# A change to a kernel

A Trainium2 kernel in raw Bass. Each change is traced through the code before it is run; then its result is given, and at the end why.

## The inputs

From the reference program:

~~~python
D_MODEL = 4096
BATCH = 1
SEQ = 256
DEPTH = 1
HEAD_DIM = 128
Q_BLOCK = 128
SUPER_LEN = 1024
ROPE_THETA = 10000.0
NORM_EPS = 1e-6
SB_HEADS = 4
DSA_HEADS = 4
DSA_KV_HEADS = 1
DSA_IDX_HEADS = 4
DSA_IDX_DIM = 64
DSA_TOPK = 256
NSA_HEADS = 4
NSA_KV_HEADS = 1
NSA_CMP_LEN = 32
NSA_CMP_STRIDE = 16
NSA_SLC_LEN = 32
NSA_N_SEL = 8
NSA_WINDOW = 512
NSA_FORCED_SCORE = 1e4
DIL_PATTERNS = ((128, 1), (512, 4), (2048, 16))
DIL_GROUPS = len(DIL_PATTERNS)
DIL_HEADS_PER_GROUP = 2
DIL_MAX_WINDOW = max(w for w, _ in DIL_PATTERNS)
N_BRANCHES = 4
GATE_RANK = 256
PEER_HEADS = 8
PEER_N_KEYS = 64
PEER_EXPERTS = PEER_N_KEYS ** 2
PEER_KEY_DIM = 128
PEER_TOPK = 16
SB_W = SB_HEADS * HEAD_DIM
DSA_Q_W = DSA_HEADS * HEAD_DIM
DSA_KV_W = DSA_KV_HEADS * HEAD_DIM
DSA_IQ_W = DSA_IDX_HEADS * DSA_IDX_DIM
NSA_Q_W = NSA_HEADS * HEAD_DIM
NSA_KV_W = NSA_KV_HEADS * HEAD_DIM
DIL_Q_W = DIL_GROUPS * DIL_HEADS_PER_GROUP * HEAD_DIM
DIL_KV_W = DIL_HEADS_PER_GROUP * HEAD_DIM
def setup_inputs(seed: int = 0) -> dict:
    key = jax.random.key(seed)
    ks = jax.random.split(key, 16)
    def nrm(k, shape, scale):
        return jax.random.normal(k, shape, jnp.float32) * scale
    return {
        'x': nrm(ks[0], (BATCH, SEQ, D_MODEL), 1.0),
        'norm_mix': 1.0 + nrm(ks[1], (DEPTH, D_MODEL), 0.02),
        'w_in': nrm(ks[2], (DEPTH, D_MODEL, IN_WIDTH), D_MODEL ** -0.5),
        'qk_gain': 1.0 + nrm(ks[3], (DEPTH, N_QK_GAINS, HEAD_DIM), 0.02),
        'nsa_pe': nrm(ks[4], (DEPTH, 2, NSA_CMP_LEN, HEAD_DIM), 0.1),
        'nsa_w1': nrm(ks[5], (DEPTH, 2, NSA_CMP_LEN, HEAD_DIM, HEAD_DIM), (NSA_CMP_LEN * HEAD_DIM) ** -0.5),
        'nsa_w2': nrm(ks[6], (DEPTH, 2, HEAD_DIM, HEAD_DIM), HEAD_DIM ** -0.5),
        'gate_down': nrm(ks[7], (DEPTH, D_MODEL, GATE_RANK), D_MODEL ** -0.5),
        'gate_up': nrm(ks[8], (DEPTH, N_BRANCHES, GATE_RANK, D_MODEL), GATE_RANK ** -0.5),
        'w_branch': nrm(ks[9], (DEPTH, BRANCH_WIDTH, D_MODEL), SB_W ** -0.5),
        'w_out': nrm(ks[10], (DEPTH, D_MODEL, D_MODEL), D_MODEL ** -0.5),
        'norm_ffn': 1.0 + nrm(ks[11], (DEPTH, D_MODEL), 0.02),
        'peer_wq': nrm(ks[12], (DEPTH, D_MODEL, PEER_HEADS * PEER_KEY_DIM), D_MODEL ** -0.5),
        'peer_subkeys': nrm(ks[13], (DEPTH, PEER_HEADS, 2, PEER_N_KEYS, PEER_KEY_DIM // 2), (PEER_KEY_DIM // 2) ** -0.5),
        'peer_u': nrm(ks[14], (DEPTH, PEER_EXPERTS, D_MODEL), D_MODEL ** -0.5),
        'peer_v': nrm(ks[15], (DEPTH, PEER_EXPERTS, D_MODEL), (PEER_HEADS * PEER_TOPK) ** -0.5),
    }
def setup_inputs(seed=0):
    import zlib
    import numpy as np
    out = dict(_drawn_inputs(seed))
    spreads = {}
    factors = {'norm_mix': 3.2, 'qk_gain': 8.0, 'nsa_pe': 3.708, 'norm_ffn': 23.199}
    for name, (base, spread) in spreads.items():
        noise = np.random.default_rng([zlib.crc32(name.encode()), seed]).standard_normal(out[name].shape)
        drawn = base * np.exp(spread * noise) if base else spread * noise
        out[name] = __import__('jax').numpy.asarray(drawn.astype(out[name].dtype))
    for name, factor in factors.items():
        out[name] = (out[name] * factor).astype(out[name].dtype)
    return out
~~~

## The kernel

This version passes the check below. Parts that the changes do not touch are left out, as marked.

~~~python
from dataclasses import dataclass
import numpy as np
import concourse.bass as bass
from concourse import mybir
F32 = mybir.dt.float32
F32R = mybir.dt.float32r
BF16 = mybir.dt.bfloat16
U32 = mybir.dt.uint32
ALU = mybir.AluOpType
ACT = mybir.ActivationFunctionType
AX = mybir.AxisListType.X
P = 128
S = 256
NT = S // P
D = 4096
# ... lines 16 to 43 left out
RING = 4
LEAD = RING - 1
CPG = KT // 2
GRP = D // 512
MERGE = ("b", "c", "d", "a")
MIX_K = {"b": 4, "c": 4, "d": 2, "a": 4}
CH_MIX = NG1 * CPG
MIX_CH, _c = {}, CH_MIX
# ... lines 52 to 54 left out
CH_OUT = _c
CH_WQ = CH_OUT + GRP * CPG
CH_U = CH_WQ + 2 * CPG
CH_V = CH_U + GRP * CPG
CH_END = CH_V + GRP * CPG
GN_MIX = NG1
GN_OUT = GN_MIX + 2 * 4 * GRP
GN_WQ = GN_OUT + GRP
GN_U = GN_WQ + 2
GN_V = GN_U + GRP
# ... lines 65 to 71 stand in the diff
    at: int
# ... lines 73 to 89 stand in the diff
    return CH_OUT + (2 * pair.order + i) * CPG + kp
NCMP = (S - 32) // 16 + 1
PH, PK = 8, 16
KB = 1024
NX2 = 24
HOT = 8
ROUNDS = S // HOT
B_READY, C_READY, D_READY, A_READY = 51, 83, 131, 179
NORM_AT = {"b": 52, "c": 91, "d": 132}
NORM_STEP = {"b": 1, "c": 2, "d": 2}
TURNS = [(52, 0, "i", (0,)), (53, 1, "i", (1,)), (54, 2, "i", (2,)),
# ... lines 101 to 104 left out
Z_TURN = 152
# ... lines 106 to 126 left out
UNITS = 4
# ... lines 128 to 152 left out
def build(nc, io):
# ... lines 154 to 189 left out
    def over(name, shape, col):
        first = PJ0 + col * 4 // 512 * 512
# ... lines 192 to 275 left out
    h_rows = at("h_rows", [P, NT, D], F32, PJ0)
    s_raw = at("s_raw", [P, 4, NF, P], F32, PJ0 + 32 * KB)
    s_hi = at("s_hi", [P, 4, NF, P], F32R, MG0)
# ... lines 279 to 304 left out
    acc = nc.alloc_psum_tensor("acc", [P, 2, NT, 512], F32)
# ... lines 306 to 309 left out
    hi_ready, lo_ready, chunk_used = sems("hi_ready", "lo_ready", "chunk_used")
    warm_ready, zero_ready = sems("warm_ready", "zero_ready")
    bank_free = sems("bank_free0", "bank_free1")
# ... lines 313 to 340 left out
    act_blocked, act_stored, act_moved = sems("act_blocked", "act_stored", "act_moved")
# ... lines 342 to 345 left out
    s_made, s_hi_done, s_lo_done = sems("s_made", "s_hi_done", "s_lo_done")
    t_made, t_hi_done, t_lo_done, t_used = sems("t_made", "t_hi_done", "t_lo_done", "t_used")
    half_done, pure_free, block_free, last_stored = sems("half_done", "pure_free", "block_free", "last_stored")
    left_done, = sems("left_done")
    gates_hi = nc.alloc_semaphore("gates_hi")
    h_stored, h_loaded, gates_put = sems("h_stored", "h_loaded", "gates_put")
    hot_c_ready, hot_q_ready, scattered = sems("hot_c_ready", "hot_q_ready", "scattered")
    wmat_ready, wmat_hi, wmat_lo = sems("wmat_ready", "wmat_hi", "wmat_lo")
# ... lines 354 to 358 left out
            instruction.then_inc(own, 1)
            eng.wait_ge(own, count[0])
        return then
# ... lines 362 to 372 stand in the diff
        return [(out_s_hi[g][:, i, q, :], out_s_lo[g][:, i, q, :]) for i in range(4)]
    def tile_rows(h):
        return slice(h * P, (h + 1) * P)
# ... lines 376 to 387 left out
    def evacuated(eng, group):
        eng.wait_ge(bank_free[group % 2], group // 2 + 1)
        if group:
            eng.wait_ge(bank_free[(group - 1) % 2], (group - 1) // 2 + 1)
# ... lines 392 to 402 left out
    MIX_STORE = {mix_end("a", n) + LEAD + 5 + i: (n, (2 * i, 2 * i + 1)) for n in range(GRP) for i in range(2)}
    MIX_LOAD = {mix_end("a", n) + LEAD + 8: n for n in range(GRP)}
# ... lines 405 to 418 left out
    with nc.Block() as block:
        @block.sync
        def _(sp):
            def load(src, slot, width, used_by=None):
                if used_by is not None:
                    sp.wait_ge(lo_ready, used_by)
                sp.dma_start(w_raw[:, slot, 0:width], src).then_inc(raw_loaded[slot], 16)
            def load_xt(c):
                sp.dma_start(xt_raw[:, 2 * c:2 * c + 2, :], io["xt"][:, 2 * c:2 * c + 2, :]).then_inc(xt_loaded[c], 16)
# ... lines 428 to 433 left out
            def load_in(chunk, g, slot, used_by=None):
                if used_by is not None:
                    sp.wait_ge(lo_ready, used_by)
# ... lines 437 to 448 left out
            for c in range(CPG, 3 * CPG):
                load_in(c, c // CPG, c % RING, c - RING + 1)
                if 0 <= c - CPG - CONST_AT < len(constants):
                    name, t, loaded = constants[c - CPG - CONST_AT]
                    sp.dma_start(t[:], io[name]).then_inc(loaded, 16)
            for g in range(3, NG1):
# ... lines 455 to 457 left out
                if g == 6:
                    sp.wait_ge(cmp_hidden, 4)
                    sp.dma_start(dil[:], io["dil"]).then_inc(dil_loaded, 16)
            def stream(first, last):
                with sp.Fori((first - CH_MIX) // RING, (last - CH_MIX) // RING) as g:
                    for c in range(RING):
                        load(io["stream"][bass.ds(g * RING + c, 1)].rearrange("a p n -> (a p) n"), c, 1024,
                             g * RING + (CH_MIX + c - RING + 1))
            def mix_store(n, parts):
                sp.wait_ge(mix_blocked, n + 1)
                if n >= 2:
                    sp.wait_ge(mix_moved[n % 2], 16 * (n // 2))
                for a in parts:
                    sp.dma_start(mix_d[n % 2][:, :, a].rearrange("b i x -> i b x"), mix_blk[n % 2][32 * a:32 * a + 32])\
                        .then_inc(mix_stored[n % 2], 16)
            def mix_load(n):
                sp.wait_ge(mix_stored[n % 2], 64 * (n // 2 + 1))
                if n >= 2:
                    sp.wait_ge(xt_lo_done, KT + 2 * (n - 1))
                sp.dma_start(mix_t[n % 2][:].rearrange("p a q k h j -> p (a q k h j)"),
                             mix_d[n % 2].rearrange("b i a x -> (b i) (a x)")).then_inc(mix_moved[n % 2], 16)
            first, last = min(MIX_STORE) // RING * RING, -(-(max(MIX_LOAD) + 1) // RING) * RING
            stream(CH_MIX, first)
            last = max(last, OUT_PLAIN)
            for s in range(first, last):
                load(io["stream"][source(s) - CH_MIX], s % RING, 1024, s - RING + 1)
                if s in MIX_STORE:
# ... lines 485 to 491 stand in the diff
                    load(io["stream"][bass.ds(m * (2 * CPG) + place, 1)].rearrange("a p n -> (a p) n"), c % RING, 1024,
# ... lines 493 to 499 stand in the diff
        @block.tensor
        def _(pe):
            def products(parity, chunk, slot, lhs, k0, width, first, last):
                wh = [w_hi[:, slot, j * width:(j + 1) * width] for j in range(2)]
                wl = [w_lo[:, slot, j * width:(j + 1) * width] for j in range(2)]
                o = [acc[:, parity, h, 0:width] for h in range(NT)]
                pe.wait_ge(hi_ready, chunk + 1)
                for j in range(2):
                    for h in range(NT):
                        pe.matmul(o[h], lhs(k0 + j, h)[0], wh[j], start=first and j == 0, stop=False)
                for j in range(2):
                    for h in range(NT):
                        pe.matmul(o[h], lhs(k0 + j, h)[1], wh[j], start=False, stop=False)
                pe.wait_ge(lo_ready, chunk + 1)
                for j in range(2):
                    for h in range(NT):
                        mm = pe.matmul(o[h], lhs(k0 + j, h)[0], wl[j], start=False, stop=last and j == 1)
                mm.then_inc(chunk_used, 1)
# ... lines 518 to 539 left out
            def branch_products(chunk, slot, lhs, k0, first, last, before):
# ... lines 541 to 543 left out
                for h in range(NT):
                    if first and h == 0 and before:
                        pe.wait_ge(term_half, before)
# ... lines 547 to 560 left out
            def xt(k, h):
# ... lines 562 to 568 left out
            def bank(parity, uses):
                if not (isinstance(uses, int) and uses == 0):
                    pe.wait_ge(bank_free[parity], uses)
            def turn(n):
# ... lines 573 to 580 left out
                else:
                    pe.wait_ge(heads_ready, "bcd".index(br) * NT + NT)
                before = [m for m in range(n) if TURNS[m][1] == b]
                if before:
                    pe.wait_ge(turned_copied, before[-1] + 1)
# ... lines 586 to 600 left out
            def turn_z():
                last = max(n for n, t in enumerate(TURNS) if t[0] < Z_TURN)
                pe.wait_ge(turned_copied, last + 1)
# ... lines 604 to 768 left out
            def between(s):
                for n, t in enumerate(TURNS):
                    if t[0] == s:
                        turn(n)
                if s == Z_TURN:
                    turn_z()
                if s in INDEX_AT:
                    index_scores(INDEX_AT.index(s))
                if s in CMP_HID:
                    cmp_hidden_part(CMP_HID.index(s))
                if s == CMP_OUT:
                    cmp_second()
                if s == CMP_OUT + 6:
                    cmp_turn()
                for i, at_slot in enumerate(PASS_AT):
                    if s == at_slot:
                        scores(i)
                    if s == at_slot + 5:
                        turn_probs(i)
                    if s == at_slot + 7:
                        weigh_values(i)
                if s in STICK_Z:
                    stick_z_scores(STICK_Z.index(s))
                if s in STICK_SUM:
                    stick_cumulate(STICK_SUM.index(s))
                if s in STICK_V:
                    stick_values(STICK_V.index(s))
                for n in range(4):
                    if s == CH_WQ + CPG * (n // 2 + 1) + TURN_Q + n % 2:
                        turn_queries(n)
                for n in range(2):
                    if s == CH_WQ + CPG * (n + 1) + SCORE_K:
                        score_keys(n)
                if s == PICKS_TURN:
                    turn_picks()
                if s in ROUND_AT:
                    scatter(ROUND_AT[s])
# ... lines 806 to 815 left out
            for s in range(CH_MIX, CH_OUT):
                b, n, j = mix_place(s)
                before = MERGE.index(b) * GRP + n
# ... lines 819 to 836 left out
            def wait_block(pair, i, h):
                if pair.order > 2:
                    pe.wait_ge(block_free, 4 * (pair.order - 3) + 2 * i + h + 1)
                elif h == 0:
                    bank(pair_bank(pair, i), group_number(pair, i) // 2)
            def fast_products(pair, kp):
                n, a = fast_count(pair, kp), place(pair, kp, 0)
                first, last, opens = kp == pair.fast[0], kp == pair.fast[-1], kp == 0
# ... lines 845 to 848 left out
                def from_t():
                    for d in range(2):
                        pe.wait_ge(t_hi_done, 2 * n + d + 1)
                        pe.wait_ge(t_lo_done, 2 * n + d + 1)
                        if d == 0:
                            thrice(side[:, 1, :], s_tile[0], t, 0, first, last)
                            thrice(side[:, 3, :], s_tile[2], t, 1, first, last)
                        else:
                            thrice(side[:, 2, :], s_tile[1], t, 2, first, last)
                of_ring = ((side[:, 0, :], xt(2 * kp, 0), wa, 0, first), (c11, xt(2 * kp + 1, 0), wa, 1, opens),
# ... lines 859 to 866 left out
                def by_lo(i):
                    o, x, w, j, start = of_ring[i]
                    pe.wait_ge(lo_ready, a + 1 + i // 2)
                    mm = pe.matmul(o, x[0], w[1][j], start=False, stop=last and i == 0)
                    if i:
# ... lines 872 to 878 stand in the diff
                if first:
                    pe.wait_ge(s_lo_done, 12 if pair.order >= 2 else 8)
                by_hi(0)
# ... lines 882 to 891 left out
                thrice(c21, xt(2 * kp + 1, 1), t, 3, opens, False).then_inc(t_used, 1)
            def last_products(slot, kp):
                for side_n in range(2):
                    cols = slice(side_n * 256, side_n * 256 + 256)
                    o = side[:, side_n, 0:256]
                    for j in range(2):
                        wh, wl = (w[:, slot, j * 512:(j + 1) * 512][:, cols] for w in (w_hi, w_lo))
                        xh, xl = xt(2 * kp + j, 1)
# ... lines 900 to 905 left out
            def plain_products(pair, kp, i):
                s = place(pair, kp, i)
                slot, last, opened = s % RING, kp == CPG - 1, pair.fast[0] == 0
# ... lines 909 to 914 stand in the diff
                    products(pair_bank(pair, i), s, slot, xt, 2 * kp, 512, kp == 0, False)
                    return
                pe.wait_ge(hi_ready, s + 1)
                for h in range(NT):
                    if kp == 1 and h == 1:
                        wait_block(pair, 1, 1)
                    if s == CH_END - 1 and h == 1:
                        pe.wait_ge(pure_free, pair.order + 1)
# ... lines 923 to 925 left out
                    for p in range(2):
                        for j in range(2):
                            pe.matmul(o, xt(2 * kp + j, h)[p], w[0][j],
# ... lines 929 to 931 left out
                    for j in range(2):
                        stop = last or (s == CH_END - 3 and h == 1)
                        mm = pe.matmul(o, xt(2 * kp + j, h)[0], w[1][j], start=False, stop=stop and j == 1)
                    if last and h == 0:
                        mm.then_inc(half_done, 1)
                mm.then_inc(chunk_used, 1)
            def pair_products(pair):
                for s in range(pair.at, pair.at + 2 * CPG):
                    kp, i = placed(pair, s)
                    if kp not in pair.fast:
# ... lines 942 to 944 left out
            for pair in OUT_PAIRS:
                pair_products(pair)
            for s in range(OUT_PLAIN, CH_V):
                g, c = (s - CH_OUT) // CPG, (s - CH_OUT) % CPG
                gn = GN_OUT + g
                if c == 0:
                    bank(gn % 2, gn // 2)
                if g == GRP:
# ... lines 953 to 971 stand in the diff
        def _(act):
            then = chain(act, act_chain)
            act.dma_start(g_mix[:], io["g_mix"]).then_inc(g_mix_loaded, 16)
            nc.scalar.preload_act_table(ACT.Sigmoid)
            def hi(chunk, slot, width, m4):
                act.wait_ge(raw_loaded[slot], raw_parts(m4) * 16)
                if not (isinstance(chunk, int) and chunk < RING):
                    act.wait_ge(chunk_used, chunk - (RING - 1))
                nc.scalar.activation(w_hi[:, slot, 0:width], w_raw[:, slot, 0:width], ACT.Copy).then_inc(hi_ready, 1)
            def squares(i, ms):
                h, half = i // 2, slice((i % 2) * 2048, (i % 2) * 2048 + 2048)
                if ms is ms_x:
# ... lines 984 to 992 left out
            def evacuate_in(g):
# ... lines 994 to 1002 left out
                e.then_inc(bank_free[g % 2], 1)
            def copy_turned(n):
# ... lines 1005 to 1008 left out
                nc.scalar.activation(flat(feat[br][:, blocks[0]:blocks[-1] + 1, :]), side[:, b, 0:len(blocks) * S],
                                     ACT.Copy).then_inc(turned_copied, 1)
# ... lines 1011 to 1028 left out
            def cmp_first(k):
# ... lines 1030 to 1033 left out
                nc.scalar.activation(flat(cmp_pc[k % 8][:, 0]), flat(cmp_raw[part]), ACT.Copy).then_inc(cmp_p1, 1)
# ... lines 1035 to 1090 left out
            def gates(s, b, n):
                before = MERGE.index(b) * GRP + n
                act.wait_ge(chunk_used, s - LEAD + 1)
                if before >= 2:
                    act.wait_ge(gate_used, before - 1)
                for h in range(NT):
                    e = nc.scalar.activation(gate[:, n % 2, h, :], acc[:, 1, h, :], ACT.Sigmoid)
                e.then_inc(bank_free[1], 1)
            def mix_hi(n):
                act.wait_ge(mix_moved[n % 2], 16 * (n // 2 + 1))
                for j in range(2):
                    k = 4 * n + 2 * j
                    nc.scalar.activation(
                        xt_hi[:, k:k + 2, :].rearrange("p k (h a j) -> p k h a j", h=NT, a=4),
                        mix_t[n % 2][:, :, j].rearrange("p a k h j -> p k h a j"), ACT.Copy).then_inc(xt_hi_done, 1)
# ... lines 1106 to 1149 left out
            def queries(n):
# ... lines 1151 to 1156 left out
                e.then_inc(bank_free[gn % 2], 1)
# ... lines 1158 to 1161 left out
            def copy_keys(n):
                act.wait_ge(key_scores, n + 1)
                for h in range(NT):
                    nc.scalar.activation(key_s[:, h, 4 * n:4 * n + 4].rearrange("p r i c -> p i r c"),
                                         side[:, 2 * n:2 * n + 2, h * S:(h + 1) * S]
                                         .rearrange("p i (r c) -> p i r c", c=64), ACT.Copy).then_inc(act_copied, 1)
# ... lines 1168 to 1171 left out
            def put_act(g):
                act.wait_ge(chunk_used, CH_U + (g + 1) * CPG)
# ... lines 1174 to 1179 left out
                e.then_inc(bank_free[(GN_U + g) % 2], 1)
# ... lines 1181 to 1186 left out
            def wmat_hi_part(q):
                act.wait_ge(wmat_ready, q + 1)
                nc.scalar.activation(flat(xt_hi[:, 2 * q:2 * q + 2, :]), flat(wmat[:, 2 * q:2 * q + 2, :]), ACT.Copy)\
                    .then_inc(wmat_hi, 1)
            def between(s):
                for half in range(2):
                    if s - half in ROWS_AT:
# ... lines 1194 to 1196 left out
                        act.dma_start(rows[:, i // 2, part], io["x"][:, i // 2, part]).then_inc(rows_loaded[i], 16)
# ... lines 1198 to 1226 left out
                if s in STICK_ABS:
                    stick_scale(STICK_ABS.index(s))
                if s in STICK_EXPS:
                    stick_exps(STICK_EXPS.index(s))
                if s in STICK_EXP:
                    stick_soft_exp(STICK_EXP.index(s))
                if s in STICK_LN:
                    stick_soft_ln(STICK_LN.index(s))
                if s in STICK_HI:
                    stick_out_hi(STICK_HI.index(s))
# ... lines 1237 to 1240 left out
                for n in range(2):
                    if s == CH_WQ + CPG * (n + 1) + LEAD:
                        queries(n)
                    if s == CH_WQ + CPG * (n + 1) + COPY_K:
                        copy_keys(n)
                for n in range(4):
                    if s == CH_WQ + CPG * (n // 2 + 1) + COPY_Q + n % 2:
                        copy_queries(n)
                if s >= CH_U + CPG and (s - CH_U) % CPG == LEAD:
                    put_act((s - CH_U) // CPG - 1)
                for ends, take, bring in ((ROW_END, rows_out, rows_in), (ACT_END, act_out, act_in)):
                    for n, end in ends.items():
                        if s - end in MOVE_OUT:
                            i = MOVE_OUT.index(s - end)
                            take(n, (2 * i, 2 * i + 1))
                        if s - end == MOVE_IN:
                            bring(n)
                for g in range(2):
                    if s == CH_OUT + OUT_S_AT[g] + 3:
# ... lines 1260 to 1264 left out
                if s == SOFTMAX_AT + 1:
                    picks_exps()
                if s - LEAD - 1 in ROUND_AT:
# ... lines 1268 to 1273 stand in the diff
                if n:
                    act.wait_ge(t_used, n)
                for d in range(2):
                    act.wait_ge(t_made, 2 * n + d + 1)
                    nc.scalar.activation(flat(hi_tile[:, d]), flat(raw[:, d]), ACT.Copy).then_inc(t_hi_done, 1)
            def hi_half(chunk, slot):
# ... lines 1280 to 1298 stand in the diff
                    t_hi_part(pair, kp)
# ... lines 1300 to 1314 stand in the diff
                    if kp in pair.fast:
                        hi_half(s + 1, (s + 1) % RING)
                        t_hi_part(pair, kp)
                    else:
                        hi(s + 1, (s + 1) % RING, 1024, (s + 1) // RING)
        @block.vector
        def _(dve):
# ... lines 1322 to 1497 left out
            def stick_mask(u):
                dve.wait_ge(stick_soft, u + 1)
                dve.wait_ge(stick_loaded, 48)
                sp = heads2(stick_l[u])
                then(nc.vector.scalar_tensor_tensor(out=sp, in0=heads2(stick_z[u]), scalar=0.0, in1=sp,
                                                    op0=ALU.max, op1=ALU.add))
                nc.vector.tensor_tensor(sp, sp, strict2, ALU.mult).then_inc(stick_masked, 1)
# ... lines 1505 to 1520 left out
            def merge(s, b, n):
                before = MERGE.index(b) * GRP + n
                if before == 0:
                    dve.wait_ge(pv_done, len(PASSES))
                dve.wait_ge(bank_free[1], GN_MIX // 2 + before + 1)
                for h in range(NT):
                    if h == 0:
                        dve.wait_ge(branch_half, before + 1)
                    else:
                        dve.wait_ge(chunk_used, s - LEAD + 1)
                    dst = rows[:, h, n * 512:(n + 1) * 512] if b == MERGE[0] else gate[:, n % 2, h, :]
                    nc.vector.tensor_tensor(dst, acc[:, 0, h, :], gate[:, n % 2, h, :], ALU.mult)\
                        .then_inc(term_half if h == 0 else bank_free[0], 1)
                dve.wait_ge(bank_free[0], (GN_MIX + 1) // 2 + before + 1)
# ... lines 1535 to 1553 left out
            def mix_lo(n):
                for j in range(2):
                    k = 4 * n + 2 * j
                    dve.wait_ge(xt_hi_done, KT + 2 * n + j + 1)
                    out, hi = (x[:, k:k + 2, :].rearrange("p k (h a j) -> p k h a j", h=NT, a=4) for x in (xt_lo, xt_hi))
                    nc.vector.tensor_tensor(out, mix_t[n % 2][:, :, j].rearrange("p a k h j -> p k h a j"),
                                            hi.bitcast(F32), ALU.subtract).then_inc(xt_lo_done, 1)
            def h_lo(q):
                dve.wait_ge(xt_hi_done, KT + q + 1)
                k = 2 * (q - KT // 2)
                for j in range(2):
                    for h in range(NT):
                        hi, lo_ = (by_block(x)[:, h] for x in h_tile(k + j))
# ... lines 1567 to 1576 left out
            def block_act(n):
                gn = GN_U + n
                dve.wait_ge(bank_free[gn % 2], gn // 2 + 1)
# ... lines 1580 to 1583 left out
            def add_rows(g, ch0, parity, rows=rows):
                dve.wait_ge(chunk_used, g * CPG + (ch0 + CPG))
                for h in range(NT):
                    dst = rows[:, h, bass.ds(g * 512, 512)]
                    e = nc.vector.tensor_tensor(dst, acc[:, parity, h, :], dst, ALU.add)
                e.then_inc(bank_free[parity], 1)
# ... lines 1590 to 1634 left out
            def place_pairs(h, r0):
                place = pair_i[:, h, r0:r0 + UNITS, :]
# ... lines 1637 to 1738 left out
            def weigh_act(q):
# ... lines 1740 to 1743 left out
                nc.vector.tensor_tensor(w, w, act_t[:, q].rearrange("p a k h j -> p k h a j"), ALU.mult)\
                    .then_inc(wmat_ready, 1)
            def wmat_lo_part(q):
                dve.wait_ge(wmat_hi, q + 1)
                if q == 4:
                    dve.wait_ge(chunk_used, CH_V)
                if q == 12:
                    dve.wait_ge(act_stored, 64 * GRP)
                nc.vector.tensor_tensor(flat(xt_lo[:, 2 * q:2 * q + 2, :]), flat(wmat[:, 2 * q:2 * q + 2, :]),
                                        flat(xt_hi[:, 2 * q:2 * q + 2, :]).bitcast(F32), ALU.subtract)\
                    .then_inc(wmat_lo, 1)
            def between(s):
# ... lines 1756 to 1810 left out
                if s in OUT_OUT:
                    dve.wait_ge(x_loaded[OUT_OUT[s]], 16)
                    add_rows(OUT_OUT[s], CH_OUT, (GN_OUT + OUT_OUT[s]) % 2)
# ... lines 1814 to 1819 left out
                if s == PICKS_TURN + LEAD + 1:
# ... lines 1821 to 1823 left out
                if s - LEAD - 1 in ROUND_AT:
                    add_gates(ROUND_AT[s - LEAD - 1])
                if s in WEIGH_AT:
# ... lines 1827 to 1841 stand in the diff
                    if 0 <= s - CH_OUT - OUT_S_AT[g] - 4 < 2:
                        out_s_lo_part(g, s - CH_OUT - OUT_S_AT[g] - 4)
            def s_sum(i):
                x = wmat[:, 0:4 * NF].rearrange("p (q e j) (h t) -> p q e j h t", e=2, j=2, h=NT)[:, :, 0]
                a11, a21, a12, a22 = (x[:, :, j, h] for j in range(2) for h in range(NT))
# ... lines 1847 to 1854 stand in the diff
                else:
                    then(e)
            def s_lo_part(i):
                dve.wait_ge(s_hi_done, 4 + i + 1)
                out, raw, hi = (x[:, 2 * i:2 * i + 2].rearrange("p i q t -> p (i q t)") for x in (s_lo, s_raw, s_hi))
                nc.vector.tensor_tensor(out, raw, hi.bitcast(F32), ALU.subtract).then_inc(s_lo_done, 2)
            def out_s_sum(g, step):
# ... lines 1862 to 1864 left out
                if step == 0:
                    dve.wait_ge(xt_lo_done, KT + 2 * (k0 // 4 + nq))
                    hi, low = (t[:, k0:k0 + 4 * nq].rearrange("p (q e j) s -> p q e (j s)", e=2, j=2)[:, :, 0]
                               for t in (xt_hi, xt_lo))
                    then(nc.vector.tensor_tensor(x.rearrange("p q j h t -> p q (j h t)"),
                                                 hi.bitcast(F32), low.bitcast(F32), ALU.add))
# ... lines 1871 to 1873 left out
                else:
                    nc.vector.tensor_tensor(raw[:, 2], a11, a21, ALU.subtract)
                    nc.vector.tensor_tensor(raw[:, 3], a12, raw[:, 1], ALU.subtract).then_inc(s_made, 1)
            def out_s_lo_part(g, i):
                dve.wait_ge(s_hi_done, 2 * g + i + 1)
                nc.vector.tensor_tensor(out_s_lo[g][:, 2 * i:2 * i + 2], out_s_raw[:, 2 * i:2 * i + 2, 0:4 - 2 * g, :],
                                        out_s_hi[g][:, 2 * i:2 * i + 2].bitcast(F32), ALU.subtract).then_inc(s_lo_done, 2)
            def t_sums(pair, kp):
                n, s = fast_count(pair, kp), place(pair, kp, 0)
                a, raw = s % RING, t_tiles[pair in OUT_PAIRS][0]
                if n == 0:
                    dve.wait_ge(s_lo_done, 8)
                else:
# ... lines 1887 to 1893 stand in the diff
                nc.vector.tensor_tensor(
                    raw[:, 0], w_raw[:, a + 1, :].rearrange("p (j n) -> p j n", j=2), w_raw[:, a:a + 2, 0:512],
                    ALU.subtract).then_inc(t_made, 1)
                dve.wait_ge(t_made, 2 * n + 1)
                then(nc.vector.tensor_tensor(raw[:, 1, 0], w_raw[:, a + 1, 512:1024], raw[:, 0, 0], ALU.subtract))
                nc.vector.tensor_tensor(raw[:, 1, 1], w_raw[:, a, 512:1024], raw[:, 1, 0], ALU.subtract)\
                    .then_inc(t_made, 1)
            def t_lo_part(pair, kp):
                n = fast_count(pair, kp)
                raw, hi_tile, lo_tile = t_tiles[pair in OUT_PAIRS]
# ... lines 1904 to 1909 left out
                nc.vector.tensor_tensor(w_lo[:, slot, 512:1024], w_raw[:, slot, 512:1024],
                                        w_hi[:, slot, 512:1024].bitcast(F32), ALU.subtract).then_inc(lo_ready, 1)
            def block_rows_of(pair, i, h):
# ... lines 1913 to 1925 stand in the diff
                    c = block_rows_of(pair, 0, 0)
                    nc.vector.tensor_tensor(c, p1, c, ALU.add)
                    then(nc.vector.tensor_copy(u, p1))
                elif step == 1:
                    then(nc.vector.tensor_tensor(u, p6, u, ALU.add))
                    then(nc.vector.tensor_tensor(v, p5, u, ALU.add))
                elif step == 2:
                    c = block_rows_of(pair, 1, 0)
                    nc.vector.tensor_tensor(c, c, v, ALU.add)
                    then(nc.vector.tensor_tensor(u, p7, u, ALU.add))
                else:
                    c = block_rows_of(pair, 0, 1)
                    nc.vector.tensor_tensor(c, c, u, ALU.add)
                    then(nc.vector.tensor_tensor(v, p5, u, ALU.add))
                    c = block_rows_of(pair, 1, 1)
                    nc.vector.tensor_tensor(c, c, v, ALU.add).then_inc(pure_free, 1)
            def add_block(pair, i, h):
                if h == 0:
                    dve.wait_ge(half_done, 2 * pair.order + i + 1)
                else:
                    dve.wait_ge(chunk_used, place(pair, CPG - 1, i) + 1)
                c = block_rows_of(pair, i, h)
                e = nc.vector.tensor_tensor(c, acc[:, pair_bank(pair, i), h, :], c, ALU.add)
                if pair in V_PAIRS:
                    e.then_inc(block_free, 1)
                elif h == 1:
                    e.then_inc(bank_free[pair_bank(pair, i)], 1)
            def end_of_pair(pair, i):
                dve.wait_ge(pure_free, pair.order + 1)
                for h in range(NT):
                    add_block(pair, i, h)
            def pair_tasks(pair, kp, i, after):
                if i == 1 and kp not in pair.fast:
                    if kp + 1 in pair.fast:
# ... lines 1960 to 1967 stand in the diff
            dve.wait_ge(g_mix_loaded, 16)
            for s in range(CH_V + 2 * CPG):
                if s < CPG:
                    for k in (2 * s, 2 * s + 1):
                        dve.wait_ge(xt_hi_done, k + 1)
# ... lines 1973 to 1979 stand in the diff
                        end_of_pair(ended, 0)
                if pair and kp in pair.fast and i == 1:
                    lo_half(s, s % RING)
                    t_lo_part(pair, kp)
                else:
                    lo(s, s % RING, 2 * chunk_width(s))
                for ended in OUT_PAIRS:
# ... lines 1987 to 2000 stand in the diff
                        lo_half(s + 1, (s + 1) % RING)
# ... lines 2002 to 2011 stand in the diff
            last = V_PAIRS[-1]
            dve.wait_ge(pure_free, last.order + 1)
            dve.wait_ge(chunk_used, CH_END - 2)
            c = block_rows_of(last, 1, 1)
            then(nc.vector.tensor_tensor(c, acc[:, pair_bank(last, 1), 1, :], c, ALU.add))
            end_of_pair(last, 0)
            add_block(last, 1, 0)
            for side_n in range(2):
# ... lines 2020 to 2024 left out
                c = block_rows_of(last, 1, 1)[:, cols]
                nc.vector.tensor_tensor(c, side[:, side_n, 0:256], c, ALU.add).then_inc(block_free, 1)
        @block.gpsimd
        def _(pool):
# ... lines 2029 to 2038 left out
            def branch_rstd(br):
                for h in range(NT):
                    pool.wait_ge(head_ms_done, "bcd".index(br) * NT + h + 1)
# ... lines 2042 to 2050 left out
            pool.wait_ge(chunk_used, CH_MIX)
            for s in range(NT):
                pool.dma_start(strict[:, s * S:S + s * P], io["strict"][:, s, s * P:S]).then_inc(stick_loaded, 16)
            pool.dma_start(tri[:], io["tri"]).then_inc(stick_loaded, 16)
            pool.wait_ge(gate_used, len(MERGE) * GRP)
            pool.dma_start(iotas[:], io["iotas"]).then_inc(iotas_loaded, 16)
            for i in range(2):
                pool.wait_ge(mix_moved[i], 16 * (GRP // 2))
            for n in range(GRP):
                pool.wait_ge(chunk_used, CH_OUT + 2 + 12 * n)
                if n == 4:
                    pool.wait_ge(pure_free, 2)
                pool.dma_start(rows[:, :, n * 512:(n + 1) * 512], io["x"][:, :, n * 512:(n + 1) * 512])\
                    .then_inc(x_loaded[n], 16)
            pool.wait_ge(chunk_used, CH_WQ)
            pool.dma_start(subkeys[:], io["subkeys"]).then_inc(subkeys_loaded, 16)
            row_rstd(rstd_h, ms_h, 8)
            evacuated(pool, GN_WQ - 1)
            for h in range(NT):
                pool.wait_ge(chunk_used, CH_WQ + CPG * (h + 1))
                pool.dma_start(io["h"][:, h, :], rows[:, h, :]).then_inc(h_stored, 16)
            pool.wait_ge(chunk_used, CH_V)
            pool.wait_ge(h_stored, 32)
            for q in range(4):
                pool.wait_ge(chunk_used, CH_V + 3 * q)
                pool.dma_start(h_rows[:, :, q * 1024:(q + 1) * 1024], io["h"][:, :, q * 1024:(q + 1) * 1024])\
# ... lines 2077 to 2086 stand in the diff
def tiles(w, width):
    k, n = w.shape
    return (w.reshape(k // 256, 2, P, n // width, width).transpose(3, 0, 2, 1, 4)
            .reshape(n // width, k // 256, P, 2 * width))
def kernel(x, norm_mix, w_in, qk_gain, nsa_pe, nsa_w1, nsa_w2, gate_down, gate_up, w_branch, w_out,
# ... lines 2092 to 2113 left out
    order = lambda w: w.reshape(64, 32, 2, D).transpose(1, 2, 0, 3).reshape(D, D)
    parts.append(tiles(order(arr["peer_u"][0]).T, 512).reshape(-1, P, 1024))
    parts.append(tiles(order(arr["peer_v"][0]), 512).reshape(-1, P, 1024))
    stream = np.concatenate(parts, axis=0)
# ... lines 2118 to 2152 left out
    io, maps = {}, {}
    for n, a in host.items():
        io[n] = nc.dram_tensor("in_" + n, a.shape, F32, kind="ExternalInput").ap()
        maps["in_" + n] = a
    out = nc.dram_tensor("out_h", (1, S, D), F32, kind="ExternalOutput").ap()
    io["h"] = nc.dram_tensor("h_rows_d", (P, NT, D), F32, kind="Internal").ap()
# ... lines 2159 to 2163 left out
~~~

## The check

Each version is built for the chip and then run in the instruction-level simulator with its race detector on. The run must end, and the outputs must be finite and agree with the reference within bounds. A version can fail by a data race, a semaphore race, a deadlock, NaN or inf, wrong values, a read of memory that it has not written, or a refusal by the build. The simulator fills memory that was never written with NaN and refuses most reads of bytes that still belong to an earlier tile.

## Change 1, to the kernel above

~~~diff
--- before.py
+++ after.py
@@ -65,7 +65,8 @@
 CH_F = CH_V + 2 * CPG
 PAIRS = GRP // 2
 FAST = (0, 2, 4, 6, 8, 10)
-NF = len(FAST)
+FAST_LAST = FAST + (12,)
+NF = len(FAST_LAST)
 @dataclass(frozen=True)
 class Pair:
     order: int
@@ -73,17 +74,35 @@
     fast: tuple
     first_t: int
 OUT_PAIRS = (Pair(0, CH_OUT, FAST[4:], 0), Pair(1, CH_OUT + 2 * CPG, FAST, 2))
-V_PAIRS = tuple(Pair(2 + m, CH_F + 2 * CPG * m, FAST, 2 + (m + 1) * NF) for m in range(PAIRS - 1))
+V_PAIRS = (Pair(2, CH_V, FAST[4:], 8), Pair(3, CH_F, FAST, 10), Pair(4, CH_F + 2 * CPG, FAST, 16),
+           Pair(5, CH_F + 4 * CPG, FAST_LAST, 22))
 OUT_PLAIN = CH_OUT + 4 * CPG
+HEAD = {0: 2, 2: 4}
+def place(pair, kp, i):
+    head = HEAD.get(pair.order, 0)
+    return pair.at + (head * i + kp if kp < head else 2 * kp + i)
+def placed(pair, s):
+    p, head = s - pair.at, HEAD.get(pair.order, 0)
+    return (p % head, p // head) if p < 2 * head else (p // 2, p % 2)
+def unrolled_pair(s):
+    if CH_V <= s < CH_F:
+        return V_PAIRS[0]
+    return OUT_PAIRS[(s - CH_OUT) // (2 * CPG)] if CH_OUT <= s < OUT_PLAIN else None
+def source(s):
+    pair = unrolled_pair(s)
+    if pair is None:
+        return s
+    kp, i = placed(pair, s)
+    return (CH_OUT + 2 * pair.order * CPG if pair in OUT_PAIRS else CH_V) + i * CPG + kp
 def place(pair, kp, i):
     return pair.at + (2 * i + kp if pair.order == 0 and kp < 2 else 2 * kp + i)
 def placed(pair, s):
     p = s - pair.at
     return (p % 2, p // 2) if pair.order == 0 and p < 4 else (p // 2, p % 2)
-def out_pair(s):
+def unrolled_pair(s):
     return OUT_PAIRS[(s - CH_OUT) // (2 * CPG)] if CH_OUT <= s < OUT_PLAIN else None
 def source(s):
-    pair = out_pair(s)
+    pair = unrolled_pair(s)
     if pair is None:
         return s
     kp, i = placed(pair, s)
@@ -362,11 +381,11 @@
     def put_part(n, g):
         return side[:, n % 2, :].rearrange("p (t g q) -> p g q t", g=2, q=32)[:, g]
     def group_number(pair, i):
-        return GN_OUT + 2 * pair.order + i if pair in OUT_PAIRS else GN_V + 2 * (pair.order - 1) + i
+        return GN_OUT + 2 * pair.order + i if pair in OUT_PAIRS else GN_V + 2 * (pair.order - 2) + i
     def pair_bank(pair, i):
         return group_number(pair, i) % 2
     def s_tiles(pair, kp):
-        q = FAST.index(kp)
+        q = FAST_LAST.index(kp)
         if pair in V_PAIRS:
             return [(s_hi[:, i, q, :], s_lo[:, i, q, :]) for i in range(4)]
         g, q = q // 4, q % 4
@@ -485,7 +504,9 @@
                     mix_store(*MIX_STORE[s])
                 if s in MIX_LOAD:
                     mix_load(MIX_LOAD[s])
-            stream(last, CH_F)
+            stream(last, CH_V)
+            for s in range(CH_V, CH_F):
+                load(io["stream"][source(s) - CH_MIX], s % RING, 1024, s - RING + 1)
             with sp.Fori(1, PAIRS) as m:
                 for c in range(2 * CPG):
                     place = CH_V - CH_MIX + (c % 2) * CPG + c // 2
@@ -493,7 +514,7 @@
                          m * (2 * CPG) + (CH_V + c - RING + 1))
             first = (GRP - 2) * 512
             for i, (h, c0, c1) in enumerate(((0, 0, 512), (1, 0, 512), (0, 512, 1024), (1, 512, 768), (1, 768, 1024))):
-                sp.wait_ge(block_free, 4 * (PAIRS - 2) + i + 1)
+                sp.wait_ge(block_free, 4 * (PAIRS - 1) + i + 1)
                 sp.dma_start(io["out"][:, h, first + c0:first + c1],
                              h_rows[:, h, first + c0:first + c1]).then_inc(last_stored, 16)
             sp.wait_ge(last_stored, 16 * 5)
@@ -872,7 +893,9 @@
                         mm.then_inc(chunk_used, 1)
                 if pair.order == 0:
                     pe.wait_ge(xt_lo_done, KT + kp + 1)
-                if first and pair.order in (1, 3, 4):
+                if pair.order == 2:
+                    pe.wait_ge(wmat_lo, kp + 1)
+                if first and pair.order in (1, 3, 4, 5):
                     pe.wait_ge(pure_free, pair.order)
                 if first and pair.order == 2:
                     pe.wait_ge(gates_put, ROUNDS)
@@ -909,6 +932,8 @@
                 w = ring(slot)
                 if pair.order == 0:
                     pe.wait_ge(xt_lo_done, KT + kp + 1)
+                if pair.order == 2:
+                    pe.wait_ge(wmat_lo, kp + 1)
                 if kp == 0:
                     wait_block(pair, i, 0)
                 if not last and not (opened and i == 1 and kp == 1) and s != CH_END - 3:
@@ -953,19 +978,6 @@
                     pe.wait_ge(xt_lo_done, KT + KT // 2 + c + 1)
                 products(gn % 2, s, s % RING, xt if s < CH_WQ else x2, 2 * c, 512, c == 0, c == CPG - 1)
                 between(s)
-            for s in range(CH_V, CH_V + CPG):
-                c = s - CH_V
-                if c == 0:
-                    bank(GN_V % 2, GN_V // 2)
-                pe.wait_ge(wmat_lo, c + 1)
-                products(GN_V % 2, s, s % RING, xt, 2 * c, 512, c == 0, c == CPG - 1)
-                between(s)
-            def group_one():
-                bank((GN_V + 1) % 2, (GN_V + 1) // 2)
-                for s in range(CH_V + CPG, CH_F):
-                    c = s - CH_V - CPG
-                    products((GN_V + 1) % 2, s, s % RING, xt, 2 * c, 512, c == 0, c == CPG - 1)
-            group_one()
             for pair in V_PAIRS:
                 pair_products(pair)
         @block.scalar
@@ -1268,6 +1280,8 @@
                     put_gates(ROUND_AT[s - LEAD - 1])
                 if s - 1 in WEIGH_AT:
                     wmat_hi_part(WEIGH_AT[s - 1])
+                if s == CH_V + 13:
+                    s_hi_part()
             def t_hi_part(pair, kp):
                 n = fast_count(pair, kp)
                 raw, hi_tile, _ = t_tiles[pair in OUT_PAIRS]
@@ -1280,19 +1294,26 @@
                 act.wait_ge(raw_loaded[slot], raw_parts(chunk // RING) * 16)
                 act.wait_ge(chunk_used, chunk - (RING - 1))
                 nc.scalar.activation(w_hi[:, slot, 512:1024], w_raw[:, slot, 512:1024], ACT.Copy).then_inc(hi_ready, 1)
+            def s_hi_part():
+                act.wait_ge(s_made, 3)
+                act.wait_ge(wmat_lo, NF)
+                for i in range(2):
+                    nc.scalar.activation(s_hi[:, 2 * i:2 * i + 2].rearrange("p i q t -> p (i q t)"),
+                                         s_raw[:, 2 * i:2 * i + 2].rearrange("p i q t -> p (i q t)"),
+                                         ACT.Copy).then_inc(s_hi_done, 1)
             def out_s_hi_part(g):
                 act.wait_ge(s_made, g + 1)
                 for i in range(2):
                     nc.scalar.activation(out_s_hi[g][:, 2 * i:2 * i + 2],
                                          out_s_raw[:, 2 * i:2 * i + 2, 0:4 - 2 * g, :], ACT.Copy).then_inc(s_hi_done, 1)
             act.wait_ge(g_mix_loaded, 16)
-            for s in range(CH_V + CPG):
+            for s in range(CH_F):
                 if s < CPG:
                     act.wait_ge(xt_loaded[s], 16)
                     for k in (2 * s, 2 * s + 1):
                         nc.scalar.activation(xt_hi[:, k, :], xt_raw[:, k, :], ACT.Copy, scale=g_mix[:, k:k + 1])\
                             .then_inc(xt_hi_done, 1)
-                pair = out_pair(s)
+                pair = unrolled_pair(s)
                 kp, i = placed(pair, s) if pair else (None, None)
                 if pair and kp in pair.fast and i == 1:
                     hi_half(s, s % RING)
@@ -1300,15 +1321,7 @@
                 else:
                     hi(s, s % RING, 2 * chunk_width(s), s // RING)
                 between(s)
-            for s in range(CH_V + CPG, CH_F):
-                hi(s, s % RING, 1024, s // RING)
-                if s == CH_F - 6:
-                    act.wait_ge(s_made, 3)
-                    for i in range(2):
-                        nc.scalar.activation(s_hi[:, 2 * i:2 * i + 2].rearrange("p i q t -> p (i q t)"),
-                                             s_raw[:, 2 * i:2 * i + 2].rearrange("p i q t -> p (i q t)"),
-                                             ACT.Copy).then_inc(s_hi_done, 1)
-            for pair in V_PAIRS:
+            for pair in V_PAIRS[1:]:
                 for kp in range(CPG):
                     s = place(pair, kp, 0)
                     hi(s, s % RING, 1024, s // RING)
@@ -1827,15 +1840,11 @@
                     weigh_act(WEIGH_AT[s])
                 if s in WMAT_LO_AT:
                     wmat_lo_part(WMAT_LO_AT[s])
-                if s == CH_V + CPG + LEAD:
-                    dve.wait_ge(h_loaded, 64)
-                    add_rows(0, CH_V, GN_V % 2, h_rows)
-                if CH_F - 12 <= s < CH_F - 8:
-                    s_sum(s - (CH_F - 12))
-                if CH_F - 5 <= s < CH_F - 3:
-                    s_lo_part(s - (CH_F - 5))
-                if s == CH_F - 1:
-                    t_sums(V_PAIRS[0], 0)
+                if CH_V + 9 <= s < CH_V + 13:
+                    s_sum(s - (CH_V + 9))
+                if s == CH_V + 14:
+                    s_lo_part(0)
+                    s_lo_part(1)
                 for g in range(2):
                     if 0 <= s - CH_OUT - OUT_S_AT[g] < 3:
                         out_s_sum(g, s - CH_OUT - OUT_S_AT[g])
@@ -1847,8 +1856,7 @@
                 in0, in1, op = ((a21, a22, ALU.add), (s_raw[:, 0], a11, ALU.subtract),
                                 (a11, a21, ALU.subtract), (a12, s_raw[:, 1], ALU.subtract))[i]
                 if i == 0:
-                    dve.wait_ge(wmat_lo, CPG)
-                    dve.wait_ge(wmat_hi, CPG)
+                    dve.wait_ge(wmat_ready, 2 * NF - 1)
                 e = nc.vector.tensor_tensor(s_raw[:, i], in0, in1, op)
                 if i == 3:
                     e.then_inc(s_made, 1)
@@ -1887,7 +1895,7 @@
                     dve.wait_ge(t_lo_done, 2 * n)
                 if kp == pair.fast[0] and pair.order == 2:
                     dve.wait_ge(s_lo_done, 12)
-                if kp == pair.fast[0] and pair.order in (1, 3, 4):
+                if kp == pair.fast[0] and pair.order in (1, 3, 4, 5):
                     dve.wait_ge(pure_free, pair.order)
                 for i in range(2):
                     dve.wait_ge(raw_loaded[a + i], raw_parts(s // RING) * 16)
@@ -1913,13 +1921,15 @@
                 if pair in OUT_PAIRS:
                     n = 2 * pair.order + i
                     return rows[:, h, n * 512:(n + 1) * 512]
-                n = 2 * (pair.order - 1) + i
+                n = 2 * (pair.order - 2) + i
                 return h_rows[:, h, n * 512:(n + 1) * 512]
             def add_pure(pair, step):
                 u, v = (t[:] for t in (out_sums if pair in OUT_PAIRS else sums))
                 p1, p5, p6, p7 = (side[:, i, :] for i in range(4))
                 if step == 0:
                     dve.wait_ge(t_used, pair.first_t + len(pair.fast))
+                    if pair.order == 2:
+                        dve.wait_ge(h_loaded, 64)
                     if pair in OUT_PAIRS:
                         for i in range(2):
                             dve.wait_ge(x_loaded[2 * pair.order + i], 16)
@@ -1960,8 +1970,11 @@
                         t_sums(pair, kp + 1)
                     elif kp == CPG - 1 and after is not None:
                         t_sums(after, 0)
-                if kp in (13, 14):
+                if kp in (13, 14) and pair.fast[-1] < 12:
                     add_pure(pair, 2 * (kp - 13) + i)
+                if kp == 15 and pair.fast[-1] == 12:
+                    add_pure(pair, 2 * i)
+                    add_pure(pair, 2 * i + 1)
             nc.vector.memset(warm[:], 0.0).then_inc(warm_ready, 1)
             nc.vector.memset(cmp_zero[:], 0.0).then_inc(zero_ready, 1)
             nc.vector.memset(half_exp, -0.5).then_inc(half_ready, 1)
@@ -1973,7 +1986,7 @@
                         nc.vector.scalar_tensor_tensor(
                             out=xt_lo[:, k, :], in0=xt_raw[:, k, :], scalar=g_mix[:, k:k + 1],
                             in1=xt_hi[:, k, :].bitcast(F32), op0=ALU.mult, op1=ALU.subtract).then_inc(xt_lo_done, 1)
-                pair = out_pair(s)
+                pair = unrolled_pair(s)
                 kp, i = placed(pair, s) if pair else (None, None)
                 for ended in OUT_PAIRS:
                     if s == ended.at + 2 * CPG + 2:
@@ -1987,14 +2000,14 @@
                     if s == ended.at + 2 * CPG + 2:
                         end_of_pair(ended, 1)
                 if pair:
-                    pair_tasks(pair, kp, i, OUT_PAIRS[1] if pair.order == 0 else None)
+                    pair_tasks(pair, kp, i, {0: OUT_PAIRS[1], 2: V_PAIRS[1]}.get(pair.order))
                 between(s)
-            for pair in V_PAIRS:
-                before = V_PAIRS[pair.order - 3] if pair.order > 2 else None
-                after = V_PAIRS[pair.order - 1] if pair.order < 4 else None
+            for pair in V_PAIRS[1:]:
+                before = V_PAIRS[pair.order - 3]
+                after = V_PAIRS[pair.order - 1] if pair.order < 5 else None
                 for kp in range(CPG):
                     s = place(pair, kp, 0)
-                    if kp == 1 and before:
+                    if kp == 1:
                         end_of_pair(before, 0)
                     lo(s, s % RING, 1024)
                     if kp in pair.fast:
@@ -2002,10 +2015,7 @@
                         t_lo_part(pair, kp)
                         continue
                     if kp == 1:
-                        if before:
-                            end_of_pair(before, 1)
-                        else:
-                            add_rows(1, CH_V, (GN_V + 1) % 2, h_rows)
+                        end_of_pair(before, 1)
                     pair_tasks(pair, kp, 0, after)
                     lo(s + 1, (s + 1) % RING, 1024)
                     pair_tasks(pair, kp, 1, after)
@@ -2077,10 +2087,7 @@
                     .then_inc(h_loaded, 16)
             pool.wait_ge(h_loaded, 64)
             for n in range(GRP - 2):
-                if n < 2:
-                    pool.wait_ge(bank_free[(GN_V + n) % 2], (GN_V + n) // 2 + 1)
-                else:
-                    pool.wait_ge(block_free, 2 * (n - 1))
+                pool.wait_ge(block_free, 2 * (n + 1))
                 pool.dma_start(io["out"][:, :, n * 512:(n + 1) * 512],
                                h_rows[:, :, n * 512:(n + 1) * 512]).then_inc(stored, 16)
             pool.wait_ge(stored, 16 * (GRP - 2))
~~~

### Trace

1. Hunks in order.
- Constants: `FAST_LAST`, `NF = len(FAST_LAST)` (6 to 7); resizes `s_raw` and `s_hi`.
- `V_PAIRS`: four pairs, orders 2 to 5, at `CH_V`, `CH_F`, `CH_F + 2 * CPG`, `CH_F + 4 * CPG`, with `first_t` 8, 10, 16, 22.
- New `HEAD`, `place`, `placed`, `unrolled_pair`, `source`; below them `out_pair` is renamed `unrolled_pair`.
- `group_number`, `s_tiles`: index bases.
- SP: stream stops at `CH_V`, then a static loop through `source(s)`; `block_free` counts raised.
- PE: waits on `wmat_lo` and `pure_free`; the two plain V groups removed.
- ACT: `s_hi_part` at `CH_V + 13`, main loop extended to `CH_F`, last loop over `V_PAIRS[1:]`.
- DVE: `s_sum` and `s_lo_part` moved, `add_rows` and the explicit `t_sums(V_PAIRS[0], 0)` removed, `pair_tasks` fed from a dict, `add_pure` placement altered.
- Pool: output stores wait on `block_free` only.

2. Which definitions are in force? The second hunk adds, in order, a set of four functions, and then the context lines follow: `def place(pair, kp, i): return pair.at + (2 * i + kp if pair.order == 0 and kp < 2 else 2 * kp + i)`, `def placed(pair, s): p = s - pair.at`, and `+def unrolled_pair(s):` with the body `return OUT_PAIRS[...] if CH_OUT <= s < OUT_PLAIN else None`, then a second `def source(s)`. Python binds a module name to its last definition. The added set is therefore replaced before `build` runs. `HEAD` is read by nothing that survives.

3. Consequences for s in `CH_V..CH_F-1`. CPG is 16, because `CPG = KT // 2` and D is 4096 with 128 rows per tile. The live `unrolled_pair(s)` returns None there. The live `source(s)` returns s. The live `place` for order 2 is `pair.at + 2 * kp + i`, interleaved with no head.

4. Does SP still load what PE expects? SP loads stream chunk s at slot s: group 0 for offsets 0 to 15, group 1 for 16 to 31. PE, in `pair_products(V_PAIRS[0])`, takes offset 0 as kp 0 i 0 and offset 1 as kp 0 i 1. Offset 1 holds kp 1 of group 0. The products are therefore of the wrong weights. That alone would make finite wrong values, if the run came to its end.

5. Out pairs, a check. For order 0 the surviving `place` and `placed` are the ones of the earlier kernel, and `FAST[4:]` is (8, 10) as before. `HEAD[0]` = 2 would give the same mapping. Their tasks go through `pair_tasks(pair, kp, i, {0: OUT_PAIRS[1], 2: ...}.get(pair.order))`, which is OUT_PAIRS[1] for order 0 and None for order 1, as before. These two pairs have 2 + 6 = 8 fast steps, and each increments `t_made`, `t_hi_done` and `t_lo_done` to totals of 16, 16 and presumably 16. The count 8 matches `Pair(2, CH_V, FAST[4:], 8)`. This closes.

6. Who does the fast work of pair 2? In ACT's loop `pair = unrolled_pair(s)` is None, so the branch taken is `hi(s, s % RING, 2 * chunk_width(s), s // RING)`; `t_hi_part` is not called. In DVE's loop `pair` is None, so `lo(...)` runs and `if pair: pair_tasks(...)` is skipped. `t_sums` is called from `pair_tasks` only, now that `t_sums(V_PAIRS[0], 0)` is removed with the block at `CH_F - 1`. So no `t_sums` runs for pair 2, and `t_made` stays 16.

7. PE's side. V_PAIRS[0].fast is (8, 10). Offsets 0 to 15 are kp 0 to 7, all plain. `pe.wait_ge(wmat_lo, kp + 1)` there asks for at most 8, while the removed loop asked for 16 over the same number of chunks, so it is looser. At offset 16, kp is 8 and `fast_products` runs. Its `n` is `fast_count(pair, kp)`; that body is left out, but `first_t` 8 and the wait `t_used, pair.first_t + len(pair.fast)` put n at 8 for the first fast step. `from_t` then waits `t_hi_done, 2 * n + d + 1` = 17 for d = 0. Step 6 leaves it at 16.

8. Can the 17th increment come from elsewhere? `t_hi_done` rises only in `t_hi_part`. The next call is in ACT's loop over `V_PAIRS[1:]`, pair 3 kp 0, n = 10, which waits first for `t_used, 10` and then `t_made, 21`. `t_used` rises on PE after `from_t`, and PE stands at 8 there. `t_made` 17 and up needs `t_sums`, and the one for pair 3 kp 0 would come from `after` in pair 2's `pair_tasks`, which is never called. On DVE, pair 3 kp 0 is in `fast`, so it goes to `t_lo_part(pair, 0)` before any `pair_tasks` of its own. No path supplies the increment.

9. Do the others run on or stop? `hi(chunk)` waits `chunk_used, chunk - 3`. With PE held inside offset 16's fast step, at most the chunks of that step have been counted, so ACT stops a few chunks on and never reaches pair 3. DVE stops on `hi_ready`, and SP on `lo_ready`. Every queue is then waiting on another.

10. Could something stop earlier? `s_sum(0)` at `CH_V + 9` waits `wmat_ready, 2 * NF - 1` = 13. It reads k up to 4 * 6 + 1 = 25, the part q = 12, so 13 is the right count. `weigh_act` runs on DVE itself, so all 13 must precede `CH_V + 9` in its order; `WEIGH_AT` is left out. If they do not, DVE waits for itself, again a hang.

11. `s_hi_part` waits `s_made, 3` (two out sums and `s_sum(3)`) and `wmat_lo, NF` = 7. `s_lo_part` adds 2 each, so `s_lo_done` goes from 8 to 12, the value that PE and `t_sums` ask for. These close.

12. Space and overlap: `s_raw` grows from 4 * 6 * 128 * 4 = 12288 to 14336 bytes a partition, from `PJ0 + 32 * KB`, just past `h_rows` (2 * 4096 * 4 = 32768 bytes). What lies behind it is left out, as is the base of `wmat`. 14336 bytes of `s_hi` equal 14 `wmat` blocks of 1024, which 7 `wmat_lo` parts cover, so the wait fits such an overlay. No race shows in the printed lines.

13. Other counts: Pool waits `block_free, 2 * (n + 1)`, with two increments per group, and SP's base 4 * 3 = 12 matches three earlier V pairs. Index bases `2 * (pair.order - 2)` give groups 0 to 7. These are consistent, but no run reaches the end of them.

14. Weighing. The certain fault on every schedule is the override of step 2: pair 2 gets no `t_sums` and no `t_hi_part`, while PE waits for `t_hi_done` 17. The mis-ordered weights of step 4 are also certain, but no output is compared when the run does not end. A race from the unseen overlays is only possible. The forecast is a deadlock in the first V pair.

Verdict before the run: it deadlocks (chance of passing: 2 in 100).

### Result

The version failed with a data race.

~~~text
PsumBankConflict: PSUM bank conflict (core 0): Activation READ(acc) and the earlier PE WRITE(acc) both use PSUM bank 2, partitions 0-31, and nothing orders them: the earlier instruction is PE instruction #7793 and engine Activation is only synchronized with PE instructions through #7785.
Prior Instruction I-11222 :  PE Matmult wait:S[lo_ready]>=569 out=[dt.float32@acc_set+1024:[[2048, 128], [1, 512]]] in=[dt.float32r@w_lo_53_set+512:[[4096, 128], [1, 512]], dt.float32r@xt_hi_49_set+4352:[[8192, 128], [1, 128]]] start_tensor_calc=False stop_tensor_calc=False tile_size=(128, 128) tile_position=(0, 0)  update:S[chunk_used]++1
Current Instruction I-15596 : ACT Activation wait:S[act_blocked]>=8 out=[dt.float32@act_rows_153_set:[[1024, 128], [64, 4], [256, 4], [1, 32]]] in=[dt.float32@acc_set+1024:[[2048, 128], [1, 512]], 0, dt.float32@small_71_set+10:[[320, 128], [1, 1]], 0] func=ActivationFunctionType.Gelu_apprx_tanh 
~~~

## Trying a fix

ACT's read of `acc` at element 1024, parity 1, is unordered with PE's write there. PE's `lo_ready` 569 and `xt_hi` offset 4352 (k 17) name kp 8 of pair 2, at chunk `CH_V` + 16 in bank `GN_V % 2`. The change runs ACT's loop to `CH_F`, so at `CH_V + CPG + LEAD` the open-ended test in `between` calls `put_act(8)`. There are only groups 0 to 7; group 7 uses the other bank. Its wait, `chunk_used` at `CH_V + CPG`, precedes that write's increment. The repair must end the test before `CH_V + CPG`, since no ninth group exists to order. Separately, step 2's override still leads to the deadlock of steps 6 to 8, so the four later definitions go too.

~~~diff
--- before.py
+++ after.py
@@ -95,17 +95,4 @@
     kp, i = placed(pair, s)
     return (CH_OUT + 2 * pair.order * CPG if pair in OUT_PAIRS else CH_V) + i * CPG + kp
-def place(pair, kp, i):
-    return pair.at + (2 * i + kp if pair.order == 0 and kp < 2 else 2 * kp + i)
-def placed(pair, s):
-    p = s - pair.at
-    return (p % 2, p // 2) if pair.order == 0 and p < 4 else (p // 2, p % 2)
-def unrolled_pair(s):
-    return OUT_PAIRS[(s - CH_OUT) // (2 * CPG)] if CH_OUT <= s < OUT_PLAIN else None
-def source(s):
-    pair = unrolled_pair(s)
-    if pair is None:
-        return s
-    kp, i = placed(pair, s)
-    return CH_OUT + (2 * pair.order + i) * CPG + kp
 NCMP = (S - 32) // 16 + 1
 PH, PK = 8, 16
@@ -1259,5 +1246,5 @@
                     if s == CH_WQ + CPG * (n // 2 + 1) + COPY_Q + n % 2:
                         copy_queries(n)
-                if s >= CH_U + CPG and (s - CH_U) % CPG == LEAD:
+                if CH_U + CPG <= s < CH_V + CPG and (s - CH_U) % CPG == LEAD:
                     put_act((s - CH_U) // CPG - 1)
                 for ends, take, bring in ((ROW_END, rows_out, rows_in), (ACT_END, act_out, act_in)):
~~~

The bound keeps `put_act(7)` at `CH_V + LEAD` and drops only the ninth call. The first definitions of `place` and `source` give pair 2 its loads and its `t_sums` and `t_hi_part` calls, so `t_hi_done` reaches 17 and the weights match. The four-chunk head fits the bank that group 7 still holds. The risk is earlier use of the `t_tiles` and `s_raw` memory, whose neighbours and `WEIGH_AT` are left out. Chance of passing: 77 in 100.

The patched version passed the check.

The run confirms that both hunks together end the race and leave the outputs within bounds; the patched version was not run on a chip. It is a cure: the ninth `put_act` call is gone, no wait is added, and the four V pairs stay. No run tested either hunk alone, so the deadlock that the override would cause rests on the code. The `t_sums` and `t_hi_part` calls come back through the first `unrolled_pair`, which returns pair 2 over its slots; the first `place` and `source` settle which chunk stands at which slot. The bound need not lie before `CH_V + CPG` either: any bound above `CH_V + LEAD` and not above `CH_V + CPG + LEAD` drops the same one call. The worry about `t_tiles`, `s_raw` and `WEIGH_AT` rested on left-out lines; no fault showed there.

## Why change 1 failed

The rule that decides the case is that two engines may not be unordered on one PSUM bank and quadrant. It comes from the message; the Trainium skill's PSUM page says that such an overlap raises `PSUM_COLLISION` and spoils reads, so a chip is at risk wherever the two accesses meet in time. Before the change, ACT's `for s in range(CH_V + CPG)` ended ahead of the stray trip, and its tail loop called no `between`.

The second fault's rule is Python's: a name bound twice at module level keeps its last definition.

The trace in hindsight. No step visited the extended calls of `between(s)` on ACT. Step 1 noted "main loop extended to `CH_F`" and step 6 checked the `hi` branch in that loop. Evaluating the printed `put_act` test at s = `CH_V + 19` would have given the ninth call.

Step 9 assumed that ACT would merely stop a few chunks on. `hi(CH_V + 19)` needs `chunk_used` `CH_V + 16`, already met when PE enters offset 16, so ACT reaches the stray read. Step 12's "No race shows in the printed lines" is false, and step 14 wrongly ranked the hang first.

The override of steps 2 to 8 is real in the code: `t_hi_done` 17 has no source. The first run shows neither that hang nor the effect of step 4's mis-ordered weights: the race stopped the simulator before any output was compared.

To carry over. When a change lengthens a loop that calls a per-slot dispatcher, evaluate every condition in the dispatcher over the added trips, above all modular tests with no upper bound, and see which PSUM bank and semaphore an extra call touches.
